# A change to a kernel

A Trainium2 kernel in Tile. Each change is traced through the code before it is run; then its result is given, and at the end why.

## The inputs

From the reference program:

~~~python
D_MODEL = 1024
BATCH = 1
SEQ = 512
DEPTH = 1
MIX_WIDTH = D_MODEL
ATTN_WIDTH = D_MODEL // 2
CONV_WIDTH = MIX_WIDTH - ATTN_WIDTH
HEAD_DIM = 64
N_HEADS = ATTN_WIDTH // HEAD_DIM
ROT_DIM = HEAD_DIM // 4
ROPE_THETA = 500000.0
MOBA_BLOCK = 256
MOBA_TOP_K = 3
Q_CHUNK = 64
CONV_WIDTH_K = 31
D_FF = 4 * D_MODEL
EPS = 1e-6
IN_COLS = 3 * ATTN_WIDTH + 2 * CONV_WIDTH
kernel_name = "hybrid_moba_conformer_parallel_heads"
_drawn_inputs = setup_inputs
def setup_inputs(seed: int = 0) -> dict:
    key = jax.random.key(seed)
    ks = jax.random.split(key, 16)
    f32 = jnp.float32
    L = DEPTH
    nrm = lambda k, shape, fan: jax.random.normal(k, shape, f32) * fan ** -0.5
    return {
        "x": jax.random.normal(ks[0], (BATCH, SEQ, D_MODEL), f32),
        "g_mix_norm": 1.0 + 0.02 * jax.random.normal(ks[1], (L, D_MODEL), f32),
        "w_in": nrm(ks[2], (L, D_MODEL, IN_COLS), D_MODEL),
        "b_glu": 0.02 * jax.random.normal(ks[3], (L, 2 * CONV_WIDTH), f32),
        "w_dw": nrm(ks[4], (L, CONV_WIDTH_K, 1, CONV_WIDTH), CONV_WIDTH_K),
        "b_dw": 0.02 * jax.random.normal(ks[5], (L, CONV_WIDTH), f32),
        "g_conv_ln": 1.0 + 0.02 * jax.random.normal(ks[6], (L, CONV_WIDTH), f32),
        "b_conv_ln": 0.02 * jax.random.normal(ks[7], (L, CONV_WIDTH), f32),
        "w_out": nrm(ks[8], (L, MIX_WIDTH, D_MODEL), MIX_WIDTH),
        "g_mlp_norm": 1.0 + 0.02 * jax.random.normal(ks[9], (L, D_MODEL), f32),
        "w_mlp_in": nrm(ks[10], (L, D_MODEL, D_FF), D_MODEL),
        "w_mlp_out": nrm(ks[11], (L, D_FF, D_MODEL), D_FF),
        "g_final": 1.0 + 0.02 * jax.random.normal(ks[12], (D_MODEL,), f32),
    }
def setup_inputs(seed=0):
    import zlib
    import numpy as np
    out = dict(_drawn_inputs(seed))
    spreads = {}
    factors = {'g_mix_norm': 5.251,
     'b_glu': 17.136,
     'b_dw': 13.095,
     'g_conv_ln': 58.118,
     'b_conv_ln': 22.66,
     'g_mlp_norm': 10.697,
     'g_final': 23.416}
    for name, (base, spread) in spreads.items():
        noise = np.random.default_rng([zlib.crc32(name.encode()), seed]).standard_normal(out[name].shape)
        drawn = base * np.exp(spread * noise) if base else spread * noise
        out[name] = __import__('jax').numpy.asarray(drawn.astype(out[name].dtype))
    for name, factor in factors.items():
        out[name] = (out[name] * factor).astype(out[name].dtype)
    return out
~~~

## The kernel

This version passes the check below. Lines that stand in the diff are not repeated here, as marked.

~~~python
# ... lines 1 to 3 stand in the diff
import concourse.tile as tile
from concourse import mybir
# ... lines 6 to 12 stand in the diff
P = 128
D = 1024
S = 512
NT = S // P
KD = D // P
AW = 512
CW = 512
NH = 8
HD = 64
HALF = 8
DFF = 4096
# ... lines 24 to 31 stand in the diff
C_BLN = 16
# ... lines 33 to 201 stand in the diff
    nc.gpsimd.memset(maskf, 0.0)
    nc.gpsimd.affine_select(maskf, maskf, pattern=[[-1, P]], base=0, channel_multiplier=1,
# ... lines 204 to 261 stand in the diff
            nc.tensor.transpose(cp[:, i * P:(i + 1) * P], accs[i][:, ts], ident)
        st = perm.tile([P, 6], F32, tag="bn", name=f"bn{t}", bufs=2)
# ... lines 264 to 362 stand in the diff
    return np.cos(ang).astype(np.float32), np.sin(ang).astype(np.float32)
def kernel(x, g_mix_norm, w_in, b_glu, w_dw, b_dw, g_conv_ln, b_conv_ln, w_out, g_mlp_norm, w_mlp_in,
           w_mlp_out, g_final):
    import concourse.bacc as bacc
    from concourse.bass_utils import run_bass_kernel_spmd
    def arr(a):
        return np.ascontiguousarray(np.asarray(a))
    pack = np.empty((P, C_END), np.float32)
    pack[:, C_BG:C_BG + 8] = arr(b_glu).reshape(8, P).T
    pack[:, C_BDW:C_BDW + 4] = arr(b_dw).reshape(4, P).T
    pack[:, C_GLN:C_GLN + 4] = arr(g_conv_ln).reshape(4, P).T
    pack[:, C_BLN:C_BLN + 4] = arr(b_conv_ln).reshape(4, P).T
# ... lines 375 to 384 stand in the diff
        "g_mlp": arr(g_mlp_norm).reshape(1, D),
        "w1": arr(w_mlp_in).reshape(D, DFF),
        "w2": arr(w_mlp_out).reshape(DFF, D),
        "g_fin": arr(g_final).reshape(1, D),
    }
    nc = bacc.Bacc("TRN2", target_bir_lowering=False, num_devices=1)
    args = [nc.dram_tensor(n, a.shape, F32, kind="ExternalInput").ap() for n, a in arrays.items()]
    args.append(nc.dram_tensor("out", (S, D), F32, kind="ExternalOutput").ap())
    with tile.TileContext(nc) as tc:
        hybrid_layer(tc, *args)
    r = run_bass_kernel_spmd(nc, [arrays], core_ids=[0])
    return r.results[0]["out"].reshape(1, S, D)
~~~

## The check

Each version is built for the chip and then run in the instruction-level simulator with its race detector on. The run must end, and the outputs must be finite and agree with the reference within bounds. A version can fail by a data race, a semaphore race, a deadlock, NaN or inf, wrong values, a read of memory that it has not written, or a refusal by the build. The simulator fills memory that was never written with NaN and refuses most reads of bytes that still belong to an earlier tile. Tile gives a tile its slot at its first write; tiles of one tag take their slots in the order in which the code first writes them, while other ready work may be reordered; a deadlock over slots is found when the kernel is built.

## Change 1, to the kernel above

~~~diff
--- before.py
+++ after.py
@@ -1,3 +1,4 @@
+from collections import deque
 from contextlib import ExitStack
 import numpy as np
 import concourse.bass as bass
@@ -6,7 +7,6 @@
 from concourse._compat import with_exitstack
 F32 = mybir.dt.float32
 FR = mybir.dt.float32r
-BF = mybir.dt.bfloat16
 AF = mybir.ActivationFunctionType
 OP = mybir.AluOpType
 AX = mybir.AxisListType
@@ -24,8 +24,9 @@
 TAPS = 31
 EPS = 1e-6
 MASKED = -(2.0 ** 127)
-POOL_BLOCKS = (0,)
+POOL_BLOCKS = (0, 2)
 CHUNK = 8
+LAG = 2
 C_BG = 0
 C_BDW = 8
 C_GLN = 12
@@ -33,169 +34,100 @@
 C_WDW = 20
 C_COS = C_WDW + 4 * TAPS
 C_SIN = C_COS + NT * HALF
-C_END = C_SIN + NT * HALF
+C_G = C_SIN + NT * HALF
+C_END = C_G + KD
 @with_exitstack
-def hybrid_layer(ctx: ExitStack, tc: tile.TileContext, x, g_mix, pack, w_in, w_out, g_mlp, w1, w2, g_fin, out):
+def hybrid_layer(ctx: ExitStack, tc: tile.TileContext, x, pack, w_in, w_out, g_mlp, w1, w2, g_fin, out):
     nc = tc.nc
     perm = ctx.enter_context(tc.tile_pool(name="perm", bufs=1))
-    psum = ctx.enter_context(tc.tile_pool(name="psum", bufs=8, space=bass.MemoryType.PSUM))
+    psum = ctx.enter_context(tc.tile_pool(name="psum", bufs=4, space=bass.MemoryType.PSUM))
+    ctx.enter_context(tc.manual_schedule())
+    def acc(name):
+        return psum.tile([P, 512], F32, tag="acc", name=name)
     def bank(name):
         return psum.tile([P, 512], F32, tag="ps", name=name)
     def f32(ap):
         return ap.bitcast(F32)
+    def stat(name):
+        return perm.tile([P, 1], F32, tag="st", name=name, bufs=32)
+    def colblock(w, c):
+        return w[:, c * P:(c + 1) * P].rearrange("(a p) b -> p a b", p=P)
+    def rowpair(w, k, c0):
+        return w[k * P:(k + 2) * P, c0:c0 + 512].rearrange("(a p) b -> p a b", p=P)
+    srcs = []
+    for i in range(4):
+        srcs += [colblock(w_in, 16 + i), colblock(w_in, 12 + i)]
+    for w in range(3):
+        srcs += [rowpair(w_in, k, w * AW) for k in range(0, KD, 2)]
+    for k0 in (0, 4):
+        for hf in range(2):
+            srcs += [rowpair(w_out, k, hf * 512) for k in (k0, k0 + 2)]
+    for c in range(DFF // P // CHUNK):
+        srcs += [colblock(w1, c * CHUNK + b) for b in range(CHUNK)]
+        for hf in range(2):
+            srcs += [rowpair(w2, c * CHUNK + k, hf * 512) for k in range(0, CHUNK, 2)]
+    raws, parts = {}, {}
+    RAW, SPL = 4, 3
+    def load_unit():
+        n = len(raws)
+        if n < len(srcs):
+            raw = perm.tile([P, 1024], F32, tag="raw", name=f"raw{n}", bufs=RAW)
+            nc.sync.dma_start(raw.rearrange("p (a b) -> p a b", a=srcs[n].shape[1]), srcs[n])
+            raws[n] = raw
+    def split_unit(hi_eng=None):
+        n = len(parts)
+        if n < len(srcs):
+            hi = perm.tile([P, 1024], FR, tag="wh", name=f"wh{n}", bufs=SPL)
+            lo = perm.tile([P, 1024], FR, tag="wl", name=f"wl{n}", bufs=SPL)
+            if hi_eng is nc.vector:
+                nc.vector.tensor_copy(hi, raws[n])
+            else:
+                nc.scalar.copy(hi, raws[n])
+            nc.vector.tensor_sub(lo, raws[n], f32(hi))
+            a = srcs[n].shape[1]
+            parts[n] = (hi.rearrange("p (a b) -> p a b", a=a), lo.rearrange("p (a b) -> p a b", a=a))
+            load_unit()
+    nunit = [0]
+    def unit(ahead=2):
+        n = nunit[0]
+        nunit[0] += 1
+        while len(parts) < min(n + 1 + ahead, len(srcs)):
+            split_unit()
+        return parts[n]
+    bgq = {"dve": deque(), "pool": deque()}
+    credit = {"dve": 0.0, "pool": 0.0}
+    share = {"dve": 0.55, "pool": 0.8}
+    def background(us):
+        for e, q in bgq.items():
+            credit[e] += us * share[e]
+            while q and credit[e] >= q[0][0]:
+                cost, fn = q.popleft()
+                credit[e] -= cost
+                fn()
+            if not q:
+                credit[e] = min(credit[e], 0.0)
+    def mm3(ps, sh, sl, mh, ml, first, last):
+        nc.tensor.matmul(ps, sh, mh, start=first, stop=False)
+        nc.tensor.matmul(ps, sh, ml, start=False, stop=False)
+        nc.tensor.matmul(ps, sl, mh, start=False, stop=last)
+        background(3 * mh.shape[-1] / 2400)
+    xt = [perm.tile([P, D], F32, tag="x", name=f"x{t}", bufs=NT) for t in range(NT)]
+    pk = perm.tile([P, C_END], F32, name="pk")
+    for t in range(2):
+        nc.sync.dma_start(xt[t], x[t * P:(t + 1) * P, :])
+    nc.sync.dma_start(pk, pack)
+    load_unit()
+    load_unit()
+    for t in range(2, NT):
+        nc.sync.dma_start(xt[t], x[t * P:(t + 1) * P, :])
+    load_unit()
+    load_unit()
+    mhalf = perm.tile([P, 1], F32, name="mhalf")
+    nc.gpsimd.memset(mhalf, -0.5)
     ident = perm.tile([P, P], F32, name="ident")
     nc.gpsimd.memset(ident, 1.0)
     nc.gpsimd.affine_select(ident, ident, pattern=[[-1, P]], base=0, channel_multiplier=1,
                             compare_op=OP.is_equal, fill=0.0)
-    ones = perm.tile([1, P], F32, name="ones")
-    nc.vector.memset(ones, 1.0)
-    mhalf = perm.tile([P, 1], F32, name="mhalf")
-    nc.vector.memset(mhalf, -0.5)
-    grow = perm.tile([1, D], F32, name="grow")
-    nc.scalar.dma_start(grow, g_mix)
-    pk = perm.tile([P, C_END], F32, name="pk")
-    xt = [perm.tile([P, D], F32, tag="x", name=f"x{t}", bufs=NT) for t in range(NT)]
-    for t in range(NT):
-        nc.sync.dma_start(xt[t], x[t * P:(t + 1) * P, :])
-    gbc = perm.tile([P, D], F32, tag="gbc", name="gmixbc", bufs=1)
-    for s in range(2):
-        gp = bank(f"gp{s}")
-        nc.tensor.matmul(gp, ones, grow[:, s * 512:(s + 1) * 512], start=True, stop=True)
-        nc.scalar.copy(gbc[:, s * 512:(s + 1) * 512], gp)
-    def rsqrt_mean(ssq, n, name, pool):
-        ms = pool.tile([P, 1], F32, tag="st", name=f"ms_{name}", bufs=24)
-        nc.vector.tensor_scalar(ms, ssq, 1.0 / n, EPS, op0=OP.mult, op1=OP.add)
-        r = pool.tile([P, 1], F32, tag="st", name=f"r_{name}", bufs=24)
-        nc.gpsimd.tensor_tensor(r, ms, mhalf, op=OP.pow)
-        return r
-    def stat(name):
-        return perm.tile([P, 1], F32, tag="st", name=name, bufs=24)
-    def load_unit(src, name, eng=None):
-        raw = perm.tile([P, 1024], F32, tag="raw", name=f"raw_{name}", bufs=4)
-        a, b = src.shape[1], src.shape[2]
-        (eng or nc.sync).dma_start(raw.rearrange("p (a b) -> p a b", a=a), src)
-        return raw
-    def split(raw, hi, lo):
-        nc.scalar.copy(hi, raw)
-        nc.vector.tensor_sub(lo, raw, f32(hi))
-    def unit(src, name, eng=None):
-        raw = load_unit(src, name, eng)
-        hi = perm.tile([P, 1024], FR, tag="wh", name=f"wh_{name}", bufs=3)
-        lo = perm.tile([P, 1024], FR, tag="wl", name=f"wl_{name}", bufs=3)
-        split(raw, hi, lo)
-        a = src.shape[1]
-        return (hi.rearrange("p (a b) -> p a b", a=a), lo.rearrange("p (a b) -> p a b", a=a))
-    def colblock(w, c):
-        return w[:, c * P:(c + 1) * P].rearrange("(a p) b -> p a b", p=P)
-    def rowpair(w, k, c0):
-        return w[k * P:(k + 2) * P, c0:c0 + 512].rearrange("(a p) b -> p a b", p=P)
-    def mm3(ps, sh, sl, mh, ml, first, last):
-        nc.tensor.matmul(ps, sh, mh, start=first, stop=False)
-        nc.tensor.matmul(ps, sh, ml, start=False, stop=False)
-        nc.tensor.matmul(ps, sl, mh, start=False, stop=last)
-    def transposed_split(src, hiT, loT, t, name):
-        for b in range(2):
-            tp = bank(f"tp_{name}_{b}")
-            for j in range(4):
-                c = 4 * b + j
-                nc.tensor.transpose(tp[:, j * P:(j + 1) * P], src[:, c * P:(c + 1) * P], ident)
-            h = hiT[:, 4 * b:4 * b + 4, t * P:(t + 1) * P]
-            l = loT[:, 4 * b:4 * b + 4, t * P:(t + 1) * P]
-            tv = tp.rearrange("p (a b) -> p a b", a=4)
-            nc.scalar.copy(h, tv)
-            nc.vector.tensor_sub(l, tv, f32(h))
-    phA = ExitStack()
-    pa = phA.enter_context(tc.tile_pool(name="pa", bufs=1))
-    xh = perm.tile([P, KD, S], FR, tag="xh", name="xh")
-    xl = perm.tile([P, KD, S], FR, tag="xl", name="xl")
-    for t in range(NT):
-        junk = perm.tile([P, D], BF, tag="junk", name=f"junk{t}")
-        ssq = stat(f"ssq{t}")
-        nc.scalar.activation(junk, xt[t], AF.Square, accum_out=ssq)
-        r = rsqrt_mean(ssq, D, f"n1{t}", perm)
-        xn = pa.tile([P, D], F32, tag="ptah", name=f"xn{t}", bufs=2)
-        nc.vector.scalar_tensor_tensor(xn, xt[t], r, gbc, op0=OP.mult, op1=OP.mult)
-        transposed_split(xn, xh, xl, t, f"x{t}")
-    nc.scalar.dma_start(pk, pack)
-    hins, accs = [], []
-    for i in range(4):
-        zs = []
-        for s in (1, 0):
-            c = 3 * AW // P + s * 4 + i
-            wh, wl = unit(colblock(w_in, c), f"u{i}{s}")
-            ps = bank(f"u{i}{s}")
-            for k in range(KD):
-                mm3(ps, wh[:, k], wl[:, k], xh[:, k], xl[:, k], k == 0, k == KD - 1)
-            zs.append(ps)
-        sg = pa.tile([P, S], F32, tag="sg", name=f"sg{i}", bufs=2)
-        nc.scalar.activation(sg, zs[0], AF.Sigmoid, bias=pk[:, C_BG + 4 + i:C_BG + 5 + i])
-        hin = pa.tile([P, TAPS - 1 + S], F32, tag="hin", name=f"hin{i}", bufs=4)
-        nc.vector.memset(hin[:, 0:TAPS - 1], 0.0)
-        nc.vector.scalar_tensor_tensor(hin[:, TAPS - 1:], zs[1], pk[:, C_BG + i:C_BG + i + 1], sg,
-                                       op0=OP.add, op1=OP.mult)
-        hins.append(hin)
-    def wtap(i, j):
-        c = C_WDW + i * TAPS + j
-        return pk[:, c:c + 1]
-    def conv(i):
-        acc = pa.tile([P, S], F32, tag="acc", name=f"acc{i}", bufs=4)
-        hin = hins[i]
-        if i in POOL_BLOCKS:
-            nc.gpsimd.tensor_scalar(acc, hin[:, 0:S], wtap(i, 0), pk[:, C_BDW + i:C_BDW + i + 1],
-                                    op0=OP.mult, op1=OP.add)
-            for j in range(1, TAPS):
-                tmp = pa.tile([P, S], F32, tag="ctmp", name=f"ct{i}_{j}", bufs=1)
-                nc.gpsimd.tensor_scalar(tmp, hin[:, j:j + S], wtap(i, j), 1.0, op0=OP.mult, op1=OP.mult)
-                nc.gpsimd.tensor_tensor(acc, acc, tmp, op=OP.add)
-        else:
-            nc.vector.tensor_scalar(acc, hin[:, 0:S], wtap(i, 0), pk[:, C_BDW + i:C_BDW + i + 1],
-                                    op0=OP.mult, op1=OP.add)
-            for j in range(1, TAPS):
-                nc.vector.scalar_tensor_tensor(acc, hin[:, j:j + S], wtap(i, j), acc, op0=OP.mult, op1=OP.add)
-        accs.append(acc)
-    qTh = pa.tile([P, 4, S], FR, name="qTh")
-    qTl = pa.tile([P, 4, S], FR, name="qTl")
-    kTh = pa.tile([P, 4, S], FR, name="kTh")
-    kTl = pa.tile([P, 4, S], FR, name="kTl")
-    vh = pa.tile([P, NT, AW], FR, name="vh")
-    vl = pa.tile([P, NT, AW], FR, name="vl")
-    for w, nm in ((0, "q"), (1, "k"), (2, "v")):
-        banks = [bank(f"{nm}{t}") for t in range(NT)]
-        for kp in range(0, KD, 2):
-            wh, wl = unit(rowpair(w_in, kp, w * AW), f"{nm}{kp}")
-            for kk in range(2):
-                k = kp + kk
-                for t in range(NT):
-                    ts = slice(t * P, (t + 1) * P)
-                    mm3(banks[t], xh[:, k, ts], xl[:, k, ts], wh[:, kk], wl[:, kk], k == 0, k == KD - 1)
-        for t in range(NT):
-            if nm == "v":
-                nc.scalar.copy(vh[:, t], banks[t])
-                nc.vector.tensor_sub(vl[:, t], banks[t], f32(vh[:, t]))
-                continue
-            qf = pa.tile([P, AW], F32, tag="qf", name=f"{nm}f{t}", bufs=2)
-            nc.scalar.activation(qf, banks[t], AF.Copy, scale=HD ** -0.5 if nm == "q" else 1.0)
-            qv = qf.rearrange("p (h d) -> p h d", h=NH)
-            cos = pk[:, C_COS + t * HALF:C_COS + (t + 1) * HALF].unsqueeze(1).to_broadcast([P, NH, HALF])
-            sin = pk[:, C_SIN + t * HALF:C_SIN + (t + 1) * HALF].unsqueeze(1).to_broadcast([P, NH, HALF])
-            rt = pa.tile([P, 4, NH, HALF], F32, tag="rope", name=f"rp{nm}{t}", bufs=2)
-            x1, x2 = qv[:, :, 0:HALF], qv[:, :, HALF:2 * HALF]
-            nc.gpsimd.tensor_tensor(rt[:, 0], x1, cos, op=OP.mult)
-            nc.gpsimd.tensor_tensor(rt[:, 1], x2, sin, op=OP.mult)
-            nc.gpsimd.tensor_tensor(rt[:, 2], x2, cos, op=OP.mult)
-            nc.gpsimd.tensor_tensor(rt[:, 3], x1, sin, op=OP.mult)
-            nc.gpsimd.tensor_tensor(x1, rt[:, 0], rt[:, 1], op=OP.subtract)
-            nc.gpsimd.tensor_tensor(x2, rt[:, 2], rt[:, 3], op=OP.add)
-            tp = bank(f"tp{nm}{t}")
-            for p in range(4):
-                nc.tensor.transpose(tp[:, p * P:(p + 1) * P], qf[:, p * P:(p + 1) * P], ident)
-            h, l = (qTh, qTl) if nm == "q" else (kTh, kTl)
-            tv = tp.rearrange("p (a b) -> p a b", a=4)
-            hs, ls = h[:, :, t * P:(t + 1) * P], l[:, :, t * P:(t + 1) * P]
-            nc.scalar.copy(hs, tv)
-            nc.vector.tensor_sub(ls, tv, f32(hs))
-    for i in range(4):
-        conv(i)
     identr = perm.tile([P, P], FR, name="identr")
     nc.vector.tensor_copy(identr, ident)
     maskf = perm.tile([P, P], F32, name="maskf")
@@ -204,58 +136,224 @@
                             compare_op=OP.is_ge, fill=MASKED)
     maskr = perm.tile([P, P], FR, name="maskr")
     nc.vector.tensor_copy(maskr, maskf)
-    mixh = perm.tile([P, KD, S], FR, tag="xh", name="mixh")
-    mixl = perm.tile([P, KD, S], FR, tag="xl", name="mixl")
-    for p in range(4):
-        for hh in range(2):
-            r0 = hh * HD
-            rows = slice(r0, r0 + HD)
-            pAh = pa.tile([P, 2, S], FR, tag="ptah", name=f"pah{p}{hh}", bufs=2)
-            pAl = pa.tile([P, 2, S], FR, tag="ptal", name=f"pal{p}{hh}", bufs=2)
-            pBh = pa.tile([P, 2, S // 2], FR, tag="ptbh", name=f"pbh{p}{hh}", bufs=2)
-            pBl = pa.tile([P, 2, S // 2], FR, tag="ptbl", name=f"pbl{p}{hh}", bufs=2)
-            for qt in range(NT):
-                n = (qt + 1) * P
-                qs = slice(qt * P, (qt + 1) * P)
-                sp = bank(f"s{p}{hh}{qt}")
-                qh, ql = qTh[rows, p, qs], qTl[rows, p, qs]
-                kh, kl = kTh[rows, p, 0:n], kTl[rows, p, 0:n]
-                nc.tensor.matmul(sp[:, 0:n], qh, kh, start=True, stop=False)
-                nc.tensor.matmul(sp[:, 0:n], qh, kl, start=False, stop=False)
-                nc.tensor.matmul(sp[:, 0:n], ql, kh, start=False, stop=False)
-                nc.tensor.matmul(sp[:, qs], identr, maskr, start=False, stop=True)
-                nm = stat(f"nm{p}{hh}{qt}")
-                nc.vector.tensor_reduce(nm, sp[:, 0:n], AX.X, OP.max, negate=True)
-                pr = pa.tile([P, S], F32, tag="pr", name=f"pr{p}{hh}{qt}", bufs=2)
-                sm = stat(f"sm{p}{hh}{qt}")
-                nc.scalar.activation(pr[:, 0:n], sp[:, 0:n], AF.Exp, bias=nm, accum_out=sm)
-                rs = stat(f"rs{p}{hh}{qt}")
-                nc.vector.reciprocal(rs, sm)
-                nc.gpsimd.tensor_scalar(pr[:, 0:n], pr[:, 0:n], rs, 1.0, op0=OP.mult, op1=OP.mult)
-                tp = bank(f"pt{p}{hh}{qt}")
-                for j in range(qt + 1):
-                    nc.tensor.transpose(tp[:, j * P:(j + 1) * P], pr[:, j * P:(j + 1) * P], ident)
-                tv = tp.rearrange("p (a b) -> p a b", a=4)
-                na = min(qt + 1, 2)
-                nc.scalar.copy(pAh[:, 0:na, qs], tv[:, 0:na])
-                nc.vector.tensor_sub(pAl[:, 0:na, qs], tv[:, 0:na], f32(pAh[:, 0:na, qs]))
-                if qt >= 2:
-                    bs = slice((qt - 2) * P, (qt - 1) * P)
-                    nc.scalar.copy(pBh[:, 0:qt - 1, bs], tv[:, 2:qt + 1])
-                    nc.vector.tensor_sub(pBl[:, 0:qt - 1, bs], tv[:, 2:qt + 1], f32(pBh[:, 0:qt - 1, bs]))
-            op = bank(f"o{p}{hh}")
-            cs = slice(p * P, (p + 1) * P)
-            for j in range(NT):
-                q0 = j * P
-                if j < 2:
-                    mh, ml = pAh[:, j, q0:], pAl[:, j, q0:]
-                else:
-                    mh, ml = pBh[:, j - 2, q0 - S // 2:], pBl[:, j - 2, q0 - S // 2:]
-                mm3(op[:, q0:], vh[:, j, cs], vl[:, j, cs], mh, ml, j == 0, j == NT - 1)
-            nc.scalar.copy(mixh[rows, p], op[rows])
-            nc.vector.tensor_sub(mixl[rows, p], op[rows], f32(mixh[rows, p]))
-    cbanks = [bank(f"cb{i}") for i in range(4)]
-    for t in range(NT):
+    def rsqrt_of(ssq, scale, add, name):
+        ms = stat(f"ms_{name}")
+        nc.gpsimd.tensor_scalar(ms, ssq, scale, add, op0=OP.mult, op1=OP.add)
+        r = stat(f"r_{name}")
+        nc.gpsimd.tensor_tensor(r, ms, mhalf, op=OP.pow)
+        return r
+    phA = ExitStack()
+    pa = phA.enter_context(tc.tile_pool(name="pa", bufs=1))
+    xh = perm.tile([P, KD, S], FR, tag="xh", name="xh")
+    xl = perm.tile([P, KD, S], FR, tag="xl", name="xl")
+    def norm1(t):
+        xn = pa.tile([P, D], F32, tag="ptah", name=f"xn{t}", bufs=2)
+        ssq = stat(f"ssq{t}")
+        nc.scalar.activation(xn, xt[t], AF.Square, accum_out=ssq)
+        r = rsqrt_of(ssq, 1.0 / D, EPS, f"n1{t}")
+        nc.vector.tensor_scalar(xn, xt[t], r, None, op0=OP.mult)
+        return xn
+    def transpose_half(xns, hf):
+        banks = [acc(f"tx{hf}{b}") for b in range(4)]
+        for s in range(2):
+            for c in range(KD):
+                nc.tensor.transpose(banks[c // 2][:, (c % 2) * 256 + s * P:(c % 2) * 256 + (s + 1) * P],
+                                    xns[s][:, c * P:(c + 1) * P], ident)
+        for c in range(KD):
+            tp = banks[c // 2][:, (c % 2) * 256:(c % 2 + 1) * 256]
+            g = pk[:, C_G + c:C_G + c + 1]
+            h, l = xh[:, c, hf * 256:(hf + 1) * 256], xl[:, c, hf * 256:(hf + 1) * 256]
+            nc.scalar.activation(h, tp, AF.Copy, scale=g)
+            nc.vector.scalar_tensor_tensor(l, tp, g, f32(h), op0=OP.mult, op1=OP.subtract)
+    def block(ps, w, mh, ml, cols=slice(0, S)):
+        for k in range(KD):
+            mm3(ps[:, cols], w[0][:, k], w[1][:, k], mh[:, k, cols], ml[:, k, cols], k == 0, k == KD - 1)
+    H0, H1 = slice(0, S // 2), slice(S // 2, S)
+    xns = [norm1(0), norm1(1)]
+    split_unit()
+    transpose_half(xns, 0)
+    split_unit()
+    xns = [norm1(2), norm1(3)]
+    hins, accs = {}, {}
+    def wtap(i, j):
+        c = C_WDW + i * TAPS + j
+        return pk[:, c:c + 1]
+    def conv_dve(i, j):
+        if j == 0:
+            nc.vector.tensor_scalar(accs[i], hins[i][:, 0:S], wtap(i, 0), pk[:, C_BDW + i:C_BDW + i + 1],
+                                    op0=OP.mult, op1=OP.add)
+        else:
+            nc.vector.scalar_tensor_tensor(accs[i], hins[i][:, j:j + S], wtap(i, j), accs[i],
+                                           op0=OP.mult, op1=OP.add)
+    def conv_pool(i, j):
+        if j == 0:
+            nc.gpsimd.tensor_scalar(accs[i], hins[i][:, 0:S], wtap(i, 0), pk[:, C_BDW + i:C_BDW + i + 1],
+                                    op0=OP.mult, op1=OP.add)
+        else:
+            tmp = pa.tile([P, S], F32, tag="ctmp", name=f"ct{i}_{j}", bufs=2)
+            nc.scalar.activation(tmp, hins[i][:, j:j + S], AF.Copy, scale=wtap(i, j))
+            nc.gpsimd.tensor_tensor(accs[i], accs[i], tmp, op=OP.add)
+    def glu(i, zg, za):
+        sg = pa.tile([P, S], F32, tag="sg", name=f"sg{i}", bufs=1)
+        nc.scalar.activation(sg, zg, AF.Sigmoid, bias=pk[:, C_BG + 4 + i:C_BG + 5 + i])
+        hin = pa.tile([P, TAPS - 1 + S], F32, tag="hin", name=f"hin{i}", bufs=4)
+        nc.gpsimd.memset(hin[:, 0:TAPS - 1], 0.0)
+        nc.vector.scalar_tensor_tensor(hin[:, TAPS - 1:], za, pk[:, C_BG + i:C_BG + i + 1], sg,
+                                       op0=OP.add, op1=OP.mult)
+        hins[i] = hin
+        accs[i] = pa.tile([P, S], F32, tag="acc", name=f"acc{i}", bufs=4)
+        e, fn, cost = ("pool", conv_pool, 1.3) if i in POOL_BLOCKS else ("dve", conv_dve, 0.67)
+        for j in range(TAPS):
+            bgq[e].append((cost, lambda i=i, j=j: fn(i, j)))
+    z = [bank(f"u{n}") for n in range(3)]
+    w = [unit(0), unit(1)]
+    block(z[0], w[0], xh, xl, H0)
+    block(z[1], w[1], xh, xl, H0)
+    transpose_half(xns, 1)
+    w.append(unit(0))
+    block(z[2], w[2], xh, xl, H0)
+    for n in range(3):
+        block(z[n], w[n], xh, xl, H1)
+        if n == 1:
+            glu(0, z[0], z[1])
+            split_unit()
+    for n in range(3, 8):
+        zn = bank(f"u{n}")
+        block(zn, unit(), xh, xl)
+        z.append(zn)
+        if n % 2:
+            glu(n // 2, z[n - 1], z[n])
+    qTh = pa.tile([P, 4, S], FR, name="qTh")
+    qTl = pa.tile([P, 4, S], FR, name="qTl")
+    kTh = pa.tile([P, 4, S], FR, name="kTh")
+    kTl = pa.tile([P, 4, S], FR, name="kTl")
+    vh = pa.tile([P, NT, AW], FR, name="vh")
+    vl = pa.tile([P, NT, AW], FR, name="vl")
+    def kmajor(banks, mh, ml, k, w, kk, first, last):
+        for t in range(NT):
+            ts = slice(t * P, (t + 1) * P)
+            mm3(banks[t], mh[:, k, ts], ml[:, k, ts], w[0][:, kk], w[1][:, kk], first, last)
+    def rope(nm, t, ps):
+        qf = pa.tile([P, AW], F32, tag="qf", name=f"{nm}f{t}", bufs=4)
+        nc.scalar.activation(qf, ps, AF.Copy, scale=HD ** -0.5 if nm == "q" else 1.0)
+        qv = qf.rearrange("p (h d) -> p h d", h=NH)
+        cos = pk[:, C_COS + t * HALF:C_COS + (t + 1) * HALF].unsqueeze(1).to_broadcast([P, NH, HALF])
+        sin = pk[:, C_SIN + t * HALF:C_SIN + (t + 1) * HALF].unsqueeze(1).to_broadcast([P, NH, HALF])
+        rt = pa.tile([P, 4, NH, HALF], F32, tag="rope", name=f"rp{nm}{t}", bufs=1)
+        x1, x2 = qv[:, :, 0:HALF], qv[:, :, HALF:2 * HALF]
+        nc.vector.tensor_tensor(rt[:, 0], x1, cos, op=OP.mult)
+        nc.vector.tensor_tensor(rt[:, 1], x2, sin, op=OP.mult)
+        nc.vector.tensor_tensor(rt[:, 2], x2, cos, op=OP.mult)
+        nc.vector.tensor_tensor(rt[:, 3], x1, sin, op=OP.mult)
+        nc.vector.tensor_tensor(x1, rt[:, 0], rt[:, 1], op=OP.subtract)
+        nc.vector.tensor_tensor(x2, rt[:, 2], rt[:, 3], op=OP.add)
+        return qf
+    def rope_transpose(nm, t, qf):
+        tp = bank(f"tp{nm}{t}")
+        for p in range(4):
+            nc.tensor.transpose(tp[:, p * P:(p + 1) * P], qf[:, p * P:(p + 1) * P], ident)
+        h, l = (qTh, qTl) if nm == "q" else (kTh, kTl)
+        tv = tp.rearrange("p (a b) -> p a b", a=4)
+        hs, ls = h[:, :, t * P:(t + 1) * P], l[:, :, t * P:(t + 1) * P]
+        nc.scalar.copy(hs, tv)
+        nc.vector.tensor_sub(ls, tv, f32(hs))
+    def project(nm, late):
+        banks = [acc(f"{nm}{t}") for t in range(NT)]
+        for kp in range(0, KD, 2):
+            w = unit()
+            for kk in range(2):
+                kmajor(banks, xh, xl, kp + kk, w, kk, kp + kk == 0, kp + kk == KD - 1)
+                if late:
+                    late.popleft()()
+        return banks
+    def roped(nm, banks):
+        qfs = [rope(nm, t, banks[t]) for t in range(NT)]
+        return deque(lambda t=t: rope_transpose(nm, t, qfs[t]) for t in range(NT))
+    qb = project("q", deque())
+    kb = project("k", roped("q", qb))
+    late = roped("k", kb)
+    vb = [acc(f"v{t}") for t in range(NT)]
+    fill = deque()
+    def add_fill(ready, banks, mh, ml, k, w, kk, first, last):
+        for t in range(NT):
+            ts = slice(t * P, (t + 1) * P)
+            fill.append((ready, lambda t=t, ts=ts: mm3(banks[t], mh[:, k, ts], ml[:, k, ts], w[0][:, kk], w[1][:, kk],
+                                                       first, last)))
+    for kp in range(0, KD, 2):
+        w = unit() if kp < 4 else None
+        for kk in range(2):
+            k = kp + kk
+            if kp < 4:
+                kmajor(vb, xh, xl, k, w, kk, k == 0, False)
+                late.popleft()()
+    slots = [(h, qt) for h in range(NH) for qt in range(NT)]
+    probs, pT = {}, {}
+    def scores(h, qt):
+        p, r0 = h // 2, (h % 2) * HD
+        rows = slice(r0, r0 + HD)
+        n = (qt + 1) * P
+        qs = slice(qt * P, (qt + 1) * P)
+        sp = bank(f"s{h}{qt}")
+        qh, ql = qTh[rows, p, qs], qTl[rows, p, qs]
+        kh, kl = kTh[rows, p, 0:n], kTl[rows, p, 0:n]
+        nc.tensor.matmul(sp[:, 0:n], qh, kh, start=True, stop=False)
+        nc.tensor.matmul(sp[:, 0:n], qh, kl, start=False, stop=False)
+        nc.tensor.matmul(sp[:, 0:n], ql, kh, start=False, stop=False)
+        nc.tensor.matmul(sp[:, qs], identr, maskr, start=False, stop=True)
+        background(n * 3 / 2400)
+        nm = stat(f"nm{h}{qt}")
+        nc.vector.tensor_reduce(nm, sp[:, 0:n], AX.X, OP.max, negate=True)
+        return sp, nm
+    def softmax(h, qt, sp, nm):
+        n = (qt + 1) * P
+        pr = pa.tile([P, S], F32, tag="pr", name=f"pr{h}{qt}", bufs=LAG + 1)
+        sm = stat(f"sm{h}{qt}")
+        nc.scalar.activation(pr[:, 0:n], sp[:, 0:n], AF.Exp, bias=nm, accum_out=sm)
+        rs = stat(f"rs{h}{qt}")
+        nc.vector.reciprocal(rs, sm)
+        nc.gpsimd.tensor_scalar(pr[:, 0:n], pr[:, 0:n], rs, 1.0, op0=OP.mult, op1=OP.mult)
+        probs[h, qt] = pr
+    def prob_transpose(h, qt):
+        if qt == 0:
+            pT[h] = [pa.tile([P, 2, S], FR, tag="ptah", name=f"pah{h}", bufs=2),
+                     pa.tile([P, 2, S], FR, tag="ptal", name=f"pal{h}", bufs=2),
+                     pa.tile([P, 2, S // 2], FR, tag="ptbh", name=f"pbh{h}", bufs=2),
+                     pa.tile([P, 2, S // 2], FR, tag="ptbl", name=f"pbl{h}", bufs=2)]
+        pr = probs.pop((h, qt))
+        tp = bank(f"pt{h}{qt}")
+        for j in range(qt + 1):
+            nc.tensor.transpose(tp[:, j * P:(j + 1) * P], pr[:, j * P:(j + 1) * P], ident)
+        background((qt + 1) * 0.107)
+        return tp
+    def prob_split(h, qt, tp):
+        pAh, pAl, pBh, pBl = pT[h]
+        qs = slice(qt * P, (qt + 1) * P)
+        tv = tp.rearrange("p (a b) -> p a b", a=4)
+        na = min(qt + 1, 2)
+        nc.scalar.copy(pAh[:, 0:na, qs], tv[:, 0:na])
+        nc.vector.tensor_sub(pAl[:, 0:na, qs], tv[:, 0:na], f32(pAh[:, 0:na, qs]))
+        if qt >= 2:
+            bs = slice((qt - 2) * P, (qt - 1) * P)
+            nc.scalar.copy(pBh[:, 0:qt - 1, bs], tv[:, 2:qt + 1])
+            nc.vector.tensor_sub(pBl[:, 0:qt - 1, bs], tv[:, 2:qt + 1], f32(pBh[:, 0:qt - 1, bs]))
+    mix = {}
+    def values(h):
+        p, r0 = h // 2, (h % 2) * HD
+        rows = slice(r0, r0 + HD)
+        pAh, pAl, pBh, pBl = pT.pop(h)
+        op = bank(f"o{h}")
+        cs = slice(p * P, (p + 1) * P)
+        for j in range(NT):
+            q0 = j * P
+            if j < 2:
+                mh, ml = pAh[:, j, q0:], pAl[:, j, q0:]
+            else:
+                mh, ml = pBh[:, j - 2, q0 - S // 2:], pBl[:, j - 2, q0 - S // 2:]
+            mm3(op[:, q0:], vh[:, j, cs], vl[:, j, cs], mh, ml, j == 0, j == NT - 1)
+        nc.scalar.copy(mix["h"][rows, p], op[rows])
+        nc.vector.tensor_sub(mix["l"][rows, p], op[rows], f32(mix["h"][rows, p]))
+    ys = {}
+    def ln_stats(t):
         ts = slice(t * P, (t + 1) * P)
         cp = bank(f"cp{t}")
         for i in range(4):
@@ -264,99 +362,193 @@
         nc.vector.bn_stats(st, cp)
         mv = perm.tile([P, 2], F32, tag="mv", name=f"mv{t}", bufs=2)
         nc.vector.bn_aggr(mv, st)
-        r = rsqrt_mean(mv[:, 1:2], 1.0, f"ln{t}", perm)
-        y = pa.tile([P, CW], F32, tag="hin", name=f"y{t}", bufs=4)
-        nc.vector.tensor_scalar(y, cp, mv[:, 0:1], r, op0=OP.subtract, op1=OP.mult)
-        for i in range(4):
-            nc.tensor.transpose(cbanks[i][:, ts], y[:, i * P:(i + 1) * P], ident)
-    for i in range(4):
-        sw = pa.tile([P, S], F32, tag="sg", name=f"sw{i}", bufs=2)
+        r = rsqrt_of(mv[:, 1:2], 1.0, EPS, f"ln{t}")
+        ys[t] = pa.tile([P, CW], F32, tag="hin", name=f"y{t}", bufs=4)
+        nc.vector.tensor_scalar(ys[t], cp, mv[:, 0:1], r, op0=OP.subtract, op1=OP.mult)
+    y0, y1 = [], []
+    units_v = [unit(0), unit(1)]
+    for n in range(2):
+        for kk in range(2):
+            k = 4 + 2 * n + kk
+            add_fill(0, vb, xh, xl, k, units_v[n], kk, False, k == KD - 1)
+    wo = {}
+    nslots = len(slots)
+    live = {}
+    for i in range(nslots + 4):
+        if i == 4:
+            share["dve"], share["pool"] = 0.3, 0.6
+        if i < nslots:
+            live[i] = scores(*slots[i])
+        tp = prob_transpose(*slots[i - LAG]) if LAG <= i < nslots + LAG else None
+        if i < nslots:
+            softmax(*slots[i], *live.pop(i))
+        if tp is not None:
+            prob_split(*slots[i - LAG], tp)
+        n = 2 if i < 8 else 1
+        while n and fill and fill[0][0] <= i:
+            fill.popleft()[1]()
+            n -= 1
+        if i == 7:
+            while fill:
+                fill.popleft()[1]()
+            for t in range(NT):
+                nc.scalar.copy(vh[:, t], vb[t])
+                nc.vector.tensor_sub(vl[:, t], vb[t], f32(vh[:, t]))
+            mix["h"] = perm.tile([P, KD, S], FR, tag="xh", name="mixh")
+            mix["l"] = perm.tile([P, KD, S], FR, tag="xl", name="mixl")
+            y0 = [acc(f"y0{t}") for t in range(NT)]
+        if i >= 7 and (i - 7) % 4 == 0:
+            h = (i - 7) // 4
+            values(h)
+            if h == 1:
+                wo[0] = unit(1)
+            if h == 5:
+                wo[2] = unit(1)
+            if h % 2 and h < 6:
+                add_fill(i + 2, y0, mix["h"], mix["l"], h // 2, wo[h // 2 // 2 * 2], h // 2 % 2, h == 1, False)
+        if i == 20:
+            while bgq["dve"] or bgq["pool"]:
+                share["dve"] = share["pool"] = 1.0
+                background(1.0)
+        if i in (22, 24, 26, 28):
+            ln_stats((i - 22) // 2)
+    while fill:
+        fill.popleft()[1]()
+    cbanks = {}
+    def ln_back(i):
+        cbanks[i] = bank(f"cb{i}")
+        for t in range(NT):
+            nc.tensor.transpose(cbanks[i][:, t * P:(t + 1) * P], ys[t][:, i * P:(i + 1) * P], ident)
+    def swish(i):
+        sw = pa.tile([P, S], F32, tag="sg", name=f"sw{i}", bufs=1)
         nc.scalar.activation(sw, cbanks[i], AF.Silu, bias=pk[:, C_BLN + i:C_BLN + i + 1],
                              scale=pk[:, C_GLN + i:C_GLN + i + 1])
-        nc.scalar.copy(mixh[:, 4 + i], sw)
-        nc.vector.tensor_sub(mixl[:, 4 + i], sw, f32(mixh[:, 4 + i]))
+        nc.vector.tensor_copy(mix["h"][:, 4 + i], sw)
+        nc.vector.tensor_sub(mix["l"][:, 4 + i], sw, f32(mix["h"][:, 4 + i]))
+    def omm(ps, k, t, w, kk, first, last):
+        ts = slice(t * P, (t + 1) * P)
+        mm3(ps, mix["h"][:, k, ts], mix["l"][:, k, ts], w[0][:, kk], w[1][:, kk], first, last)
+    ln_back(0)
+    ln_back(1)
+    swish(0)
+    swish(1)
+    for t in range(NT):
+        omm(y0[t], 3, t, wo[2], 1, False, False)
+    ln_back(2)
+    ln_back(3)
+    swish(2)
+    swish(3)
+    w = [unit(0), unit(1)]
+    for t in range(NT):
+        ps = bank(f"y1{t}")
+        y1.append(ps)
+        for k in range(4):
+            omm(ps, k, t, w[k // 2], k % 2, k == 0, False)
     phA.close()
     pm = ctx.enter_context(tc.tile_pool(name="pm", bufs=1, reuse_waits="tile"))
     gml = perm.tile([P, D], F32, tag="gbc", name="gmlpbc", bufs=1)
-    nc.sync.dma_start(gml, bass.AP(tensor=g_mlp.tensor, offset=g_mlp.offset, ap=[[0, P], [1, D]]))
-    banks = [bank(f"y0{t}") for t in range(NT)]
-    for kp in range(0, KD, 2):
-        wh, wl = unit(rowpair(w_out, kp, 0), f"wo{kp}")
+    nc.scalar.dma_start(gml, bass.AP(tensor=g_mlp.tensor, offset=g_mlp.offset, ap=[[0, P], [1, D]]))
+    c0 = {}
+    def half_ssq(t, name):
+        hn = pm.tile([P, D], F32, tag="ostage", name=f"{name}{t}", bufs=2)
+        ssq = stat(f"ssq0{name}{t}")
+        nc.scalar.activation(hn[:, 0:512], xt[t][:, 0:512], AF.Square, accum_out=ssq)
+        c0[t] = stat(f"c0{name}{t}")
+        nc.gpsimd.tensor_scalar(c0[t], ssq, 1.0 / D, EPS, op0=OP.mult, op1=OP.add)
+    def norm(t, g, name):
+        hn = pm.tile([P, D], F32, tag="ostage", name=f"{name}n{t}", bufs=2)
+        ssq = stat(f"ssq1{name}{t}")
+        nc.scalar.activation(hn[:, 512:], xt[t][:, 512:], AF.Square, accum_out=ssq)
+        r = rsqrt_of(ssq, 1.0 / D, c0[t], f"{name}{t}")
+        nc.vector.scalar_tensor_tensor(hn, xt[t], r, g, op0=OP.mult, op1=OP.mult)
+        return hn
+    for n in range(2):
+        w = unit(1)
         for kk in range(2):
-            k = kp + kk
             for t in range(NT):
-                ts = slice(t * P, (t + 1) * P)
-                mm3(banks[t], mixh[:, k, ts], mixl[:, k, ts], wh[:, kk], wl[:, kk], k == 0, k == KD - 1)
+                omm(y0[t], 4 + 2 * n + kk, t, w, kk, False, n == 1 and kk == 1)
+    w = [unit(0), unit(1)]
     for t in range(NT):
-        nc.vector.tensor_add(xt[t][:, 0:512], xt[t][:, 0:512], banks[t])
-    ffh = pm.tile([P, CHUNK, 512], FR, tag="ffh", name="woh")
-    ffl = pm.tile([P, CHUNK, 512], FR, tag="ffl", name="wol")
-    for kp in range(0, KD, 2):
-        raw = load_unit(rowpair(w_out, kp, 512), f"wo1{kp}")
-        split(raw.rearrange("p (a b) -> p a b", a=2), ffh[:, kp:kp + 2], ffl[:, kp:kp + 2])
+        nc.vector.tensor_add(xt[t][:, 0:512], xt[t][:, 0:512], y0[t])
+        half_ssq(t, "h")
     hTh = pm.tile([P, KD, S], FR, name="hTh")
     hTl = pm.tile([P, KD, S], FR, name="hTl")
+    def transpose_tile(t, src):
+        for b in range(2):
+            tp = acc(f"th{t}{b}")
+            for j in range(4):
+                c = 4 * b + j
+                nc.tensor.transpose(tp[:, j * P:(j + 1) * P], src[:, c * P:(c + 1) * P], ident)
+            h = hTh[:, 4 * b:4 * b + 4, t * P:(t + 1) * P]
+            l = hTl[:, 4 * b:4 * b + 4, t * P:(t + 1) * P]
+            tv = tp.rearrange("p (a b) -> p a b", a=4)
+            nc.scalar.copy(h, tv)
+            nc.vector.tensor_sub(l, tv, f32(h))
+    hns = []
     for t in range(NT):
-        ts = slice(t * P, (t + 1) * P)
-        ps = bank(f"y1{t}")
-        for k in range(KD):
-            mm3(ps, mixh[:, k, ts], mixl[:, k, ts], ffh[:, k], ffl[:, k], k == 0, k == KD - 1)
-        nc.vector.tensor_add(xt[t][:, 512:], xt[t][:, 512:], ps)
-        junk = perm.tile([P, D], BF, tag="junk", name=f"junkm{t}")
-        ssq = stat(f"ssqm{t}")
-        nc.scalar.activation(junk, xt[t], AF.Square, accum_out=ssq)
-        r = rsqrt_mean(ssq, D, f"n2{t}", perm)
-        hn = pm.tile([P, D], F32, tag="ostage", name=f"hn{t}", bufs=2)
-        nc.vector.scalar_tensor_tensor(hn, xt[t], r, gml, op0=OP.mult, op1=OP.mult)
-        transposed_split(hn, hTh, hTl, t, f"h{t}")
-    gfi = perm.tile([P, D], F32, tag="gbc", name="gfinbc", bufs=1)
-    nc.sync.dma_start(gfi, bass.AP(tensor=g_fin.tensor, offset=g_fin.offset, ap=[[0, P], [1, D]]))
+        for k in range(4, KD):
+            omm(y1[t], k, t, w[(k - 4) // 2], k % 2, False, k == KD - 1)
+        nc.vector.tensor_add(xt[t][:, 512:], xt[t][:, 512:], y1[t])
+        if t >= 2:
+            transpose_tile(t - 2, hns[t - 2])
+        hns.append(norm(t, gml, "h"))
     NCH = DFF // P // CHUNK
+    ff = {}
+    def relu_square(c, b, ps):
+        rl = pm.tile([P, S], F32, tag="rl", name=f"rl{c}_{b}", bufs=2)
+        nc.scalar.activation(rl, ps, AF.Relu)
+        sq = pm.tile([P, S], F32, tag="sq", name=f"sq{c}_{b}", bufs=2)
+        nc.vector.tensor_mul(sq, rl, rl)
+        nc.scalar.copy(ff["h"][:, b], sq)
+        nc.vector.tensor_sub(ff["l"][:, b], sq, f32(ff["h"][:, b]))
+    gfi = None
     for c in range(NCH):
-        ffh = pm.tile([P, CHUNK, S], FR, tag="ffh", name=f"ffh{c}")
-        ffl = pm.tile([P, CHUNK, S], FR, tag="ffl", name=f"ffl{c}")
-        for b in range(CHUNK):
-            wh, wl = unit(colblock(w1, c * CHUNK + b), f"w1{c}_{b}")
+        ff["h"] = pm.tile([P, CHUNK, S], FR, tag="ffh", name=f"ffh{c}")
+        ff["l"] = pm.tile([P, CHUNK, S], FR, tag="ffl", name=f"ffl{c}")
+        b0 = 0
+        if c == 0:
+            w = [unit(0), unit(1)]
+            z = [bank("ff0_0"), bank("ff0_1")]
+            block(z[0], w[0], hTh, hTl, H0)
+            transpose_tile(2, hns[2])
+            block(z[1], w[1], hTh, hTl, H0)
+            transpose_tile(3, hns[3])
+            for n in range(2):
+                block(z[n], w[n], hTh, hTl, H1)
+                relu_square(c, n, z[n])
+            b0 = 2
+            gfi = perm.tile([P, D], F32, tag="gbc", name="gfinbc", bufs=1)
+            nc.scalar.dma_start(gfi, bass.AP(tensor=g_fin.tensor, offset=g_fin.offset, ap=[[0, P], [1, D]]))
+        for b in range(b0, CHUNK):
             ps = bank(f"ff{c}_{b}")
-            for k in range(KD):
-                mm3(ps, wh[:, k], wl[:, k], hTh[:, k], hTl[:, k], k == 0, k == KD - 1)
-            rl = pm.tile([P, S], F32, tag="rl", name=f"rl{c}_{b}", bufs=2)
-            nc.scalar.activation(rl, ps, AF.Relu)
-            sq = pm.tile([P, S], F32, tag="sq", name=f"sq{c}_{b}", bufs=2)
-            nc.vector.tensor_mul(sq, rl, rl)
-            nc.scalar.copy(ffh[:, b], sq)
-            nc.vector.tensor_sub(ffl[:, b], sq, f32(ffh[:, b]))
-        lastc = c == NCH - 1
+            block(ps, unit(), hTh, hTl)
+            relu_square(c, b, ps)
+        def zmm(ps, k, t, w, first, last):
+            ts = slice(t * P, (t + 1) * P)
+            mm3(ps, ff["h"][:, k, ts], ff["l"][:, k, ts], w[0][:, k % 2], w[1][:, k % 2], first, last)
         for hf in range(2):
             cols = slice(hf * 512, (hf + 1) * 512)
-            banks = [bank(f"z{c}{hf}{t}") for t in range(NT)]
-            tail = CHUNK - 4 if (lastc and hf == 1) else CHUNK
-            units = []
-            for kp in range(0, CHUNK, 2):
-                wh, wl = unit(rowpair(w2, c * CHUNK + kp, hf * 512), f"w2{c}{hf}{kp}")
-                if kp >= tail:
-                    units.append((kp, wh, wl))
-                    continue
-                for kk in range(2):
-                    k = kp + kk
+            banks = [acc(f"z{c}{hf}{t}") for t in range(NT)]
+            final = c == NCH - 1 and hf == 1
+            tail = CHUNK - 4 if final else CHUNK
+            for kp in range(0, tail, 2):
+                w = unit()
+                for k in (kp, kp + 1):
                     for t in range(NT):
-                        ts = slice(t * P, (t + 1) * P)
-                        mm3(banks[t], ffh[:, k, ts], ffl[:, k, ts], wh[:, kk], wl[:, kk], k == 0, k == CHUNK - 1)
+                        zmm(banks[t], k, t, w, k == 0, k == CHUNK - 1)
+            if not final:
+                for t in range(NT):
+                    nc.vector.tensor_add(xt[t][:, cols], xt[t][:, cols], banks[t])
+                    if c == NCH - 1:
+                        half_ssq(t, "f")
+                continue
+            w = [unit(0), unit(1)]
             for t in range(NT):
-                ts = slice(t * P, (t + 1) * P)
-                for kp, wh, wl in units:
-                    for kk in range(2):
-                        k = kp + kk
-                        mm3(banks[t], ffh[:, k, ts], ffl[:, k, ts], wh[:, kk], wl[:, kk], False, k == CHUNK - 1)
+                for k in range(tail, CHUNK):
+                    zmm(banks[t], k, t, w[(k - tail) // 2], False, k == CHUNK - 1)
                 nc.vector.tensor_add(xt[t][:, cols], xt[t][:, cols], banks[t])
-                if lastc and hf == 1:
-                    junk = perm.tile([P, D], BF, tag="junk", name=f"junkf{t}")
-                    ssq = stat(f"ssqf{t}")
-                    nc.scalar.activation(junk, xt[t], AF.Square, accum_out=ssq)
-                    r = rsqrt_mean(ssq, D, f"n3{t}", perm)
-                    ot = pm.tile([P, D], F32, tag="ostage", name=f"ot{t}", bufs=2)
-                    nc.vector.scalar_tensor_tensor(ot, xt[t], r, gfi, op0=OP.mult, op1=OP.mult)
-                    nc.sync.dma_start(out[t * P:(t + 1) * P, :], ot)
+                ot = norm(t, gfi, "f")
+                nc.sync.dma_start(out[t * P:(t + 1) * P, :], ot)
 def _rope_tables():
     inv = np.float32(500000.0) ** (-np.arange(HALF, dtype=np.float32) * np.float32(2.0) / np.float32(2 * HALF))
     ang = np.arange(S, dtype=np.float32)[:, None] * inv.astype(np.float32)[None, :]
@@ -375,10 +567,10 @@
     pack[:, C_WDW:C_COS] = arr(w_dw).reshape(TAPS, 4, P).transpose(2, 1, 0).reshape(P, 4 * TAPS)
     cos, sin = _rope_tables()
     pack[:, C_COS:C_SIN] = cos.reshape(NT, P, HALF).transpose(1, 0, 2).reshape(P, NT * HALF)
-    pack[:, C_SIN:C_END] = sin.reshape(NT, P, HALF).transpose(1, 0, 2).reshape(P, NT * HALF)
+    pack[:, C_SIN:C_G] = sin.reshape(NT, P, HALF).transpose(1, 0, 2).reshape(P, NT * HALF)
+    pack[:, C_G:C_END] = arr(g_mix_norm).reshape(KD, P).T
     arrays = {
         "x": arr(x).reshape(S, D),
-        "g_mix": arr(g_mix_norm).reshape(1, D),
         "pack": pack,
         "w_in": arr(w_in).reshape(D, -1),
         "w_out": arr(w_out).reshape(D, D),
~~~

### Trace

1. Hunks in order.
- Header: adds `deque`, drops `BF`, `POOL_BLOCKS=(0,2)`, `LAG=2`, and a `C_G` column group of `pk`.
- Head: `g_mix` and the broadcast go. PSUM pool becomes tags "acc" and "ps", 4 bufs each. `manual_schedule` is entered. A global `srcs` list feeds "raw" (4), "wh"/"wl" (3). Conv work goes to `bgq`.
- Norm/projection: `norm1`, `transpose_half`, half-width `block`, `glu`, rope on Vector.
- Attention: a pipelined loop over 32 slots, V's tail and y0 as `fill`.
- Tail: split sums of squares, y1 in bank tag "ps", `transpose_tile` of tiles 2 and 3 deferred into the first MLP chunk.
- Host: packs `g_mix_norm` into `C_G`, removes the `g_mix` array.

2. Arguments and constants. `arrays` gives x, pack, w_in, w_out, g_mlp, w1, w2, g_fin, and then out; the signature has that order. C_WDW=20, C_COS=144, C_SIN=176, C_G=208, C_END=216. Column 208+c of partition p holds g[128c+p], which matches the transposed feature chunk c in `transpose_half`. `xn` is x*r, so h = g*tp and l = g*tp - h. The values agree with the old gamma multiply.

3. Does SBUF fit? perm: x 16384, pk 864, raw 16384, wh+wl 24576, xh+xl 32768, four 128-column constants 2048, st 32 slots at 32 bytes 1024, bn+mv 128, mhalf 32, gbc 4096: 98304. pa: ptah 8192, ptal 8192, ptbh+ptbl 8192, ctmp 4096, sg 2048, hin 8704, acc 8192, q/k 32768, v 16384, qf 8192, rope 1024, pr 6144: 112128, counting ptah and ptal once each. Sum 210432 against about 212,800. The same accounting gives 211680 for the passing version (ones, grow, junk present; qf, pr and ctmp smaller), so the new sum is lower. pm is 81920, less than pa. PSUM is 4+4 banks = 8. Space holds.

4. Does the order of `srcs` match its consumers? Units 0-7 are columns 16+i, 12+i, and `glu(n//2, z[n-1], z[n])` takes gate then value. Units 8-19 are q, k, v. Units 20,21 are w_out rows 0-3 for half 0, used by `wo[0]`, `wo[2]`. Units 22,23 are half 1, used by y1 with `w[k // 2]`. Units 24,25 are rows 4-7 half 0 (y0), and 26,27 half 1 (y1). Then 8 of w1 and 8 of w2 per chunk, 92 in all. The match is exact.

5. Can three "wh" slots deadlock? It is enough here that split n+3 follows the last read of unit n in emission order. Start: parts 0,1, then `unit(1)` adds 2. The `split_unit()` at n==1 makes part 3 after z[0]'s H1 block: slot 0 free. n=3: parts 4,5 take slots of 1,2, whose blocks are done. V: `unit()` 17 splits 19 over 16, read already; `units_v` splits 20 over 17, read already. At i=11 part 21 replaces 18, and the fill was drained at i=7. At i=27 part 22 replaces 19. y1's `unit(1)` is n=23 and splits 23,24 over 20,21: `fill` is drained and `omm(y0[t], 3, ...)` is above it. Unit 24 splits 25 over 22, after y1's loop. `[unit(0), unit(1)]` 26,27 splits 27,28 over 24,25, done. Last: unit 89 keeps 89,90,91. No cycle.

6. Raw slots: four loads, then each split n precedes load n+4 into slot n. For these slots the sync queue only waits on earlier splits.

7. PSUM "acc": tx0 (4), tx1 (4), q, k, v, y0, th, z. The argument `roped("q", qb)` is evaluated before `project` runs, so q's reads precede k's first writes. V's banks stay held through i=7, and every bank in the interval uses "ps". At i=7 V is copied out before y0 is first written at i=13. `transpose_tile(0)` follows the y0 adds. "ps": z0,z1,z2,u3, then u4 after `glu(0)`. Each attention trip frees its score and transpose banks. cb0-3: y1_0 needs cb0, read by `swish(0)`. y1 takes all four, and no "ps" tile is requested until the adds free them.

8. Do start flags lose sums? z[0] H0 finishes k=7, later H1 starts in the same bank. The Trainium skill's PSUM page says `first_mm` clears bits, not data; H0 receives no further addition, so its values stay. V: start only at k=0, fills continue with False, no other start in those banks. y0: start at h==1 with k=0, then k=1,2 from h=3,5, k=3, then 4-7 with last at k=7. Eight products each, none repeated.

9. Attention loop. Trip 0 scores only; trip 2 transposes slot 0; trip 7 runs `values(0)`, whose head's probabilities were split at i=2..5. Sixteen V fills run two per trip over i=0..7, so vh exists before `values(0)`. Head 7: slots 28..31 split at i=30..33, `values(7)` at i=35, last trip 35. pT pair h+2 is first written at i=4h+10, after values(h) at 4h+7. pr has 3 slots and at most slots i-1, i live after the transpose. The pB windows for j=3 start at 128, written at qt=3.

10. mix takes xh's slot: are xh readers finished? The last are V fills for k=7, drained at i=7 above the allocation. mix chunks 0-3 come from `values`, and fills for h odd are ready at i+2. Chunks 4-7 come from `swish` before their products.

11. Is the conv complete before `ln_stats`? The `while` at i==20 drains both queues, since credit rises each pass; i=22 begins statistics. `fn` is local to each `glu` call, so late binding does not mix engines. y tiles take hin slots after all taps. Operands on Pool (`hins`, `tmp`, `ssq`, `mv`, `c0`) are all in SBUF.

12. Norm split: c0 = ssq0/D+EPS, then ssq1/D+c0. The h half is taken after y0's add, the second after y1's add. c0 outlives at most 20 new "st" tiles, under 32. ostage: norm(2) follows `transpose_tile(0)`, norm(3) follows tile 1. hns[2] and hns[3] are transposed before block H1 reads columns 256-511. Block H0 needs only tiles 0,1. gfi reuses gbc after norm(3).

13. Bank conflicts: in `transpose_half` ScalarE reads chunk 1 while VectorE may read chunk 0 of one bank. Tile orders two engines on one bank within a tensor, reads included, so this closes. `AF.Copy` with a per-partition scale is within the skill's ScalarE description of scale as a pointer operand. Rope on Vector reads two SBUF inputs from partition 0.

14. Forecast: the riskiest new access is the slot reuse of "wh"/"wl" around `wo[0]` and `wo[2]`, which live across much of attention. The final `while fill` drain and the k=3 `omm` loop close it. The remaining doubt is how `manual_schedule` treats slots, which the printed lines do not show. The version is expected to pass.

Verdict before the run: it passes the check (chance of passing: 84 in 100).

### Result

The version passed the check.

## Why change 1 passed

A near version deadlocked:

~~~text
DeadlockException: Deadlock detected!
Tile k2_828 (needed by I-846, InstMatmult from kernel.py::110) is waiting for a slot of tag 'acc' of pool 'psum' (bufs=4); all of that tag's slots are held by k0_826, k1_827, q2_633, q3_634.
Tile raw19_910 (needed by I-911, InstDMACopy from kernel.py::75) is waiting for a slot of tag 'raw' of pool 'perm' (bufs=4); all of that tag's slots are held by raw15_683, raw16_726, raw17_769, raw18_834.
If the tiles on a line above must be live at the same time, raise bufs= for their tag or give some of them another tag.
  line 592, in kernel: with tile.TileContext(nc) as tc:
~~~

From that version to this one:

~~~diff
--- before.py
+++ after.py
@@ -235,5 +235,5 @@
             mm3(banks[t], mh[:, k, ts], ml[:, k, ts], w[0][:, kk], w[1][:, kk], first, last)
     def rope(nm, t, ps):
-        qf = pa.tile([P, AW], F32, tag="qf", name=f"{nm}f{t}", bufs=2)
+        qf = pa.tile([P, AW], F32, tag="qf", name=f"{nm}f{t}", bufs=4)
         nc.scalar.activation(qf, ps, AF.Copy, scale=HD ** -0.5 if nm == "q" else 1.0)
         qv = qf.rearrange("p (h d) -> p h d", h=NH)
@@ -268,13 +268,6 @@
         return banks
     def roped(nm, banks):
-        late = deque()
-        first = [rope(nm, 0, banks[0]), rope(nm, 1, banks[1])]
-        def go(t):
-            rope_transpose(nm, t, first[t])
-            if t + 2 < NT:
-                first.append(rope(nm, t + 2, banks[t + 2]))
-        for t in range(NT):
-            late.append(lambda t=t: go(t))
-        return late
+        qfs = [rope(nm, t, banks[t]) for t in range(NT)]
+        return deque(lambda t=t: rope_transpose(nm, t, qfs[t]) for t in range(NT))
     qb = project("q", deque())
     kb = project("k", roped("q", qb))
~~~

The place most easily broken is the handover of the four "acc" banks from q to k. `project` writes all of `banks[0]` to `banks[3]` in its first `kmajor`, and only after that calls `late.popleft()()`. Under `manual_schedule` no read of the q banks may therefore wait for PE work emitted behind that `kmajor`; emitting every read before it, with a "qf" slot for each, is enough.

`qfs = [rope(nm, t, banks[t]) for t in range(NT)]` does this. The argument `roped("q", qb)` is evaluated before `project` runs, so all four `nc.scalar.activation(qf, ps, ...)` reads come first. `bufs=4` for "qf" goes with it, because all four qf tiles stay live until their deferred transposes.

The near version roped only tiles 0 and 1 at once and left 2 and 3 to `go(0)` and `go(1)`. These run after k's first and second `kmajor`. k0 and k1 took the slots of q0 and q1. k2 then waited for a slot, while q2's reader was emitted behind k2's matmuls. The message names this set: k2_828 waits, and k0_826, k1_827, q2_633 and q3_634 hold.

The raw19_910 line is likely a consequence. That load follows the split of unit 15, whose "wh" and "wl" slots wait for unit 12's k products.

The deciding rule is slot assignment at first write in emission order, together with `manual_schedule`, under which each engine issues its instructions in the order written, so that nothing behind k2's matmuls on PE can run first. The slot part comes from the stated check, and the message confirms it.

The trace in hindsight. The forecast was right. Step 7 decided it: "q's reads precede k's first writes" is exactly what the near version lacked. Recounted: 210432 bytes against 211680, 92 units, 16 V fills in trips 0 to 7, and eight y0 products per bank all hold. One phrase is inaccurate: step 9 says "Trip 0 scores only", but trip 0 also runs `softmax` for slot 0 and issues two V fills; only the transpose and split are absent, and nothing in the forecast rests on it. Step 14 ranks the "wh"/"wl" reuse as riskiest, while the near run broke at the "acc" handover that step 7 had closed. Its doubt about `manual_schedule` rested on unprinted behaviour. The pass settles that this emission order builds, and the simulator accepts the bank sharing of step 13. No chip run is shown.

To carry over. Under `manual_schedule`, when the readers of a PSUM group are deferred into the loop that fills the next group of the same tag, list every old bank's last read and check that it is emitted before the new group's first write that needs its slot. Check also that the staging tag has a slot for each tile kept live meanwhile.
